# A change to a kernel

A Trainium2 kernel in raw Bass. Each change is traced through the code before it is run; then its result is given, and at the end why.

## The inputs

From the reference program:

~~~python
D_MODEL = 1024
BATCH = 1
SEQ = 256
DEPTH = 2
DEC_BATCH = 8
DEC_SEQ = 1
PAST_LEN = 256
PAGE_SIZE = 128
N_HEADS = 16
HEAD_DIM = D_MODEL // N_HEADS
MOBA_BLOCK = 256
MOBA_TOPK = 3
QUERY_CHUNK = 64
CONV_WIDTH = 31
D_FF = 2816
N_EXPERTS = 8
MOE_TOPK = 2
D_FF_EXPERT = 3584
EXPERT_GROUP = 128
N_ATTN_LAYERS = (DEPTH + 1) // 2
N_CONV_LAYERS = DEPTH // 2
LN_EPS = 1e-5
DEEPNORM_ALPHA = (2 * DEPTH) ** 0.25
DEEPNORM_BETA = (8 * DEPTH) ** -0.25
kernel_name = 'moba_conformer_moe_decoder_step'
~~~

The reference program's inputs, by name, type and shape:

~~~text
x_prompt: float32 [1, 256, 1024]
x_sample: float32 [8, 1, 1024]
cache_k: float32 [1, 20, 128, 16, 64]
cache_v: float32 [1, 20, 128, 16, 64]
state_conv: float32 [1, 8, 30, 1024]
page_table: int32 [8, 2]
c_prompt: float32 [1, 1024]
c_sample: float32 [8, 1024]
ada_w: float32 [2, 1024, 6144]
ada_b: float32 [2, 6144]
ln_g: float32 [2, 2, 1024]
ln_b: float32 [2, 2, 1024]
attn_w_qkv: float32 [1, 1024, 3072]
attn_w_o: float32 [1, 1024, 1024]
conv_w_pw1: float32 [1, 1024, 2048]
conv_b_pw1: float32 [1, 2048]
conv_w_dw: float32 [1, 31, 1024]
conv_b_dw: float32 [1, 1024]
conv_ln_g: float32 [1, 1024]
conv_ln_b: float32 [1, 1024]
conv_w_pw2: float32 [1, 1024, 1024]
conv_b_pw2: float32 [1, 1024]
ffn_w1: float32 [1, 1024, 2816]
ffn_w3: float32 [1, 1024, 2816]
ffn_w2: float32 [1, 2816, 1024]
moe_w_router: float32 [1, 1024, 8]
moe_b_router: float32 [1, 8]
moe_w1: float32 [1, 8, 1024, 3584]
moe_w3: float32 [1, 8, 1024, 3584]
moe_w2: float32 [1, 8, 3584, 1024]
~~~

## The kernel

This version passes the check below. Parts that the changes do not touch are left out, as marked.

~~~python
from contextlib import ExitStack
import concourse.bass as bass
from concourse import mybir
F32 = mybir.dt.float32
F32R = mybir.dt.float32r
I32 = mybir.dt.int32
U32 = mybir.dt.uint32
ALU = mybir.AluOpType
ACT = mybir.ActivationFunctionType
AX = mybir.AxisListType
P = 128
D = 1024
# ... lines 13 to 15 left out
T = TP + NS
# ... lines 17 to 23 left out
NE = 8
FE = 3584
SMALL = 64
COLUMNS = 3 * NE
MAX_SMALL = NE
MAX_LARGE = 2 * T // (SMALL + 1)
LIST = MAX_SMALL + MAX_LARGE + 2
# ... lines 31 to 45 left out
CHUNKS = ((0, 2), (2, 2), (4, 2), (6, 1))
NCH = len(CHUNKS)
WBUF = 3
# ... lines 49 to 60 left out
LAST_W3 = [EXPERT_SLOTS.index(("w3", p, 2 * CHUNKS[p][1] - 1)) for p in range(NCH)]
TURN_AT = [n + 2 for n in LAST_W3]
Y_AT = (2, 5)
GATE_AT, GATE_ROWS_AT, NEXT_AT, GATHER_AT = 10, 24, 24, ES - 5
def build(nc, x_prompt, x_sample, cache_k, cache_v, state_conv, page_table, c_prompt, c_sample,
# ... lines 66 to 70 left out
    with ctx:
        def sb(name, shape, dt=F32, at=ctx):
            return at.enter_context(nc.sbuf_tensor(name, shape, dt))
        sems = {}
        def ev(name):
            if name not in sems:
                sems[name] = ctx.enter_context(nc.semaphore(name))
            return sems[name]
# ... lines 79 to 83 left out
        w_hi_all = sb("w_hi", [P, WBUF * SLOTW], F32R)
        w_lo_all = sb("w_lo", [P, WBUF * SLOTW], F32R)
# ... lines 86 to 93 left out
        before = sb("before", [P, P])
        iota_slot = sb("iota_slot", [P, P])
        iota_e = sb("iota_e", [P, NE])
        iota_place = sb("iota_place", [P, LIST])
        column_v = sb("column_v", [P, COLUMNS])
        expert_v = sb("expert_v", [P, COLUMNS])
# ... lines 100 to 105 left out
        wr = sb("wr", [P, KC, NE])
        br = sb("br", [1, NE])
        pages_sb = sb("pages_sb", [1, NS * PAGES], I32)
# ... lines 109 to 184 left out
        moe = ExitStack()
        x_s = sb("x_s", [P, KC, 2, SMALL], F32R, at=moe)
        x_m = sb("x_m", [P, 2, KC, P], F32R, at=moe)
        g_buf = sb("g_buf", [P, 2, SLOTW], F32R, at=moe)
        h_rows = sb("h_rows", [P, 2, 1024], at=moe)
        g_cols = sb("g_cols", [P, 512], at=moe)
        sel_s = sb("sel_s", [P, 3, 3 * SMALL], F32R, at=moe)
        sel_m = sb("sel_m", [P, 3, P], F32R, at=moe)
        joint = sb("joint", [P, SMALL], at=moe)
        iota_twice = sb("iota_twice", [P, P], at=moe)
        iota_mid = sb("iota_mid", [P, 3 * SMALL], at=moe)
        logit = sb("logit", [P, 3, NE], at=moe)
        top = sb("top", [P, 3, 8], at=moe)
        topi = sb("topi", [P, 3, 8], U32, at=moe)
        topf = sb("topf", [P, 3, 2], at=moe)
        dif = sb("dif", [P, 3], at=moe)
        edif = sb("edif", [P, 3], at=moe)
        gts = sb("gts", [P, 3, 2], at=moe)
        oh = sb("oh", [P, 2, 3, NE], at=moe)
        sel = sb("sel", [P, 3, NE], at=moe)
# ... lines 205 to 210 stand in the diff
        over = sb("over", [P, 5, NE], at=moe)
        base_s = sb("base_s", [P, NE], at=moe)
        listed = sb("listed", [P, COLUMNS], at=moe)
        scan = sb("scan", [P, 2, 2 * COLUMNS], at=moe)
        place = sb("place", [P, COLUMNS], at=moe)
        at_place = sb("at_place", [P, LIST, COLUMNS], at=moe)
        at_value = sb("at_value", [P, LIST, COLUMNS], at=moe)
        n_items = sb("n_items", [P, 4], I32, at=moe)
# ... lines 219 to 224 stand in the diff
        h_tok_lo.append(sb("h_tok_lo2", [P, D], F32R, at=moe)[:, :])
        hflat = hT[:, :, :].rearrange("p c t -> p (c t)")
        out_sb = hflat[:, 0:D]
        gsel_t = hflat[:, D:D + 384].rearrange("p (i n) -> p i n", i=3)
        gs = hflat[:, D + 384:D + 384 + T]
        y_rows = [ring[:, i, 0:D] for i in range(3)]
        moe.close()
# ... lines 232 to 277 left out
        index = {s[0]: n for n, s in enumerate(stream)}
# ... lines 279 to 292 left out
        def slot_of(name, w=256):
            return ring[:, index[name] % RING, :].rearrange("p (k n) -> p k n", n=w)
        def wait_slot(eng, name):
            n = index[name]
            eng.wait_ge(slot_sem[n % RING], loaded[n])
        psum_filled, psum_drained = ev("psum_filled"), ev("psum_drained")
# ... lines 299 to 317 stand in the diff
            c = slice((n % WBUF) * SLOTW, (n % WBUF + 1) * SLOTW)
            return w_hi_all[:, c], w_lo_all[:, c]
        h1_b, h3_b, out_b, t_b = (banks[:, i:i + 2, :] for i in (0, 2, 4, 6))
# ... lines 321 to 325 left out
        class Steps:
            def __init__(self, eng, sem):
                self.eng, self.sem, self.n, self.open = eng, sem, {}, {}
# ... lines 329 to 334 left out
            def add(self, sem, by):
                self.settle()
                self.eng.sem_inc(sem, by)
                self.n[id(sem)] = self.n.get(id(sem), 0) + by
            def reach(self, behind):
                self.eng.wait_ge(self.sem, self.n[id(self.sem)] - behind)
            def settle(self):
                for key, sem in self.open.items():
                    self.eng.wait_ge(sem, self.n[key])
                self.open = {}
            def announce(self, name):
                self.settle()
                self.eng.sem_inc(ev(name), 1)
        @block_.tensor
        def _(pe):
# ... lines 350 to 358 left out
            def slot_done(name):
                used[index[name]] = (psum_filled, len(order))
# ... lines 361 to 366 left out
            def dense(slots, x_hi, x_lo, behind=None):
                for s in slots:
                    wait_split(s)
                    for m in range(2):
# ... lines 371 to 377 left out
                        if behind is not None:
                            behind(s, m)
# ... lines 380 to 417 left out
            def mean_behind(i, z):
                def behind(s, m):
                    n = behind.n
                    behind.n += 1
                    if n >= 2:
                        mean_chunk(i, z, n - 2)
                behind.n = 0
                return behind
# ... lines 426 to 549 left out
            behind = mean_behind(1, zT)
# ... lines 551 to 609 left out
            behind = mean_behind(3, zT)
            dense([("p2", 0)], h_hi, h_lo, behind)
            while pending:
                ada_turn()
            dense([("p2", j) for j in range(1, 4)], h_hi, h_lo, behind)
# ... lines 615 to 635 left out
            pe.sem_inc(ev("moe_units_used"), WBUF)
            def rows_small(w):
                pe.wait_ge(ev("small_sel_ready"), w + 1)
                for b in range(2):
                    for h, c0 in ((h_tok_hi, SMALL), (h_tok_lo, 0)):
                        for i, (t0, tn) in enumerate(TILES):
                            mm = pe.matmul(banks[:, b, :], sel_s[0:tn, i, c0:c0 + P], h[i][0:tn, b * 512:(b + 1) * 512],
                                           start=(c0 > 0 and i == 0), stop=(c0 == 0 and i == 2))
                mm.then_inc(ev("small_rows_filled"), 1)
            def cols_small(w):
                pe.wait_ge(ev("small_rows_kept"), w + 1)
                for k in range(KC):
                    mm = pe.transpose(banks[:, 2 + k // 4, k % 4 * P:(k % 4 + 1) * P], h_rows[:, 0, k * P:(k + 1) * P], ident[:, :])
                mm.then_inc(ev("small_x_filled"), 1)
            def rows_large(d):
                pe.wait_ge(ev("large_sel_ready"), d + 1)
                for n, h in enumerate((h_tok_hi, h_tok_lo)):
                    for b in range(2):
                        for i, (t0, tn) in enumerate(TILES):
                            mm = pe.matmul(banks[:, 2 * n + b, :], sel_m[0:tn, i, :], h[i][0:tn, b * 512:(b + 1) * 512],
                                           start=(i == 0), stop=(i == 2))
                    mm.then_inc(ev("large_rows_filled"), 1)
            def cols_large(d):
                for n in range(2):
                    pe.wait_ge(ev("large_rows_kept"), 2 * d + n + 1)
                    for k in range(KC):
                        mm = pe.transpose(banks[:, 2 * n + k // 4, k % 4 * P:(k % 4 + 1) * P], h_rows[:, n, k * P:(k + 1) * P], ident[:, :])
                    mm.then_inc(ev("large_x_filled"), 1)
            def y_part(w, part):
                if part == 0:
                    pe.wait_ge(ev("moe_out_kept"), w + 1)
                    pe.wait_ge(ev("moe_gs_kept"), w + 1)
                    pe.wait_ge(ev("moe_y_zeroed"), 1)
                else:
                    pe.wait_ge(ev("moe_y_added"), 4 * w + 2)
                for k in range(4 * part, 4 * part + 4):
                    mm = pe.matmul(y_bank(k), out_sb[:, k * P:(k + 1) * P], gs[:, :], start=True, stop=True)
                mm.then_inc(ev("moe_y_filled"), 1)
            def gate_rows(w):
                pe.wait_ge(ev("moe_gsel_ready"), w + 1)
                for i, (t0, tn) in enumerate(TILES):
                    mm = pe.transpose(banks[:, 7, t0:t0 + tn], gsel_t[0:tn, i, :], ident[0:tn, 0:tn])
                mm.then_inc(ev("moe_gs_filled"), 1)
            def turn_small(w, p):
                pe.wait_ge(ev("moe_h3_kept"), NCH * w + p + 1)
# ... lines 681 to 685 left out
            def turn_large(w, p):
                pe.wait_ge(ev("moe_h3_kept"), NCH * w + p + 1)
# ... lines 688 to 695 left out
            def unit(w, n, x_passes, g_passes):
# ... lines 697 to 700 left out
                if kind == "w2":
                    if part == 0:
                        pe.wait_ge(ev("moe_g_lo_ready"), NCH * w + p + 1)
                    last = 2 * wide - 1
                    for t in (2 * part, 2 * part + 1):
                        for b in range(2):
                            c = slice((t % 2) * 1024 + b * 512, (t % 2) * 1024 + (b + 1) * 512)
                            for i, (g, y) in enumerate(g_passes(p, t, hi[:, c], lo[:, c])):
                                mm = pe.matmul(out_b[:, b, :], g, y, start=(p == 0 and t == 0 and i == 0),
                                               stop=(p == NCH - 1 and t == 2 * last + 1 and i == len(g_passes(p, t, hi, lo)) - 1),
# ... lines 711 to 728 left out
                return (g, hi), (g, lo)
            def x_large(k, hi, lo):
                return (x_m[:, 0, k, :], hi), (x_m[:, 0, k, :], lo), (x_m[:, 1, k, :], hi)
# ... lines 732 to 748 stand in the diff
                                pe.wait_ge(ev("moe_y_added"), 4 * w)
                        turn_small(w, TURN_AT.index(n))
                    if n == GATE_ROWS_AT:
                        pe.wait_ge(ev("moe_g_lo_ready"), NCH * w + 2)
                        gate_rows(w)
# ... lines 754 to 763 stand in the diff
                    if n in (8, 20, 32):
                        pe.wait_ge(ev("moe_h1_kept"), NCH * w + 1 + (8, 20, 32).index(n))
                    if n in (12, 24, 34):
# ... lines 767 to 773 stand in the diff
                        turn_large(w, TURN_AT.index(n))
                    if n == GATE_ROWS_AT:
                        pe.wait_ge(ev("moe_g_lo_ready"), NCH * w + 2)
                        gate_rows(w)
                    if n == LAST_W3[2] + 1:
                        pe.wait_ge(ev("moe_gs_kept"), w + 1)
                    if n == GATHER_AT:
                        rows_large(d + 1)
                    if n == GATHER_AT + 1:
# ... lines 783 to 794 stand in the diff
            for half in range(2):
                pe.wait_ge(ev("y_ready"), half + 1)
                for i, (t0, tn) in enumerate(TILES):
# ... lines 798 to 802 left out
        def _(act):
# ... lines 804 to 816 left out
            def split(name):
                q, n = split_no[name], index[name]
# ... lines 819 to 841 left out
            def exps(c):
                for hh in range(2):
                    act.wait_ge(ev("scores_ready"), 2 * c + hh + 1)
                    for i, cols in enumerate((slice(0, P), slice(P, 384))):
                        k = 2 * hh + i
                        last = act.activation(P_p[:, hh, cols], S_p[:, hh, cols], ACT.Exp, bias=st_p[:, 4 + k:5 + k],
                                              scale=0.125, accum_out=st_p[:, 8 + k:9 + k])
                        last.then_inc(ev("exps_ready"), 1)
# ... lines 850 to 911 left out
            for half in range(2):
                act.wait_ge(ev("conv_normed"), half + 1)
                for c in range(4 * half, 4 * half + 4):
                    last = act.activation(hT[:, c, :], ydw[:, c, :], ACT.Silu, scale=prm[:, PRM_CLG + c:PRM_CLG + c + 1],
                                          bias=prm[:, PRM_CLB + c:PRM_CLB + c + 1])
                    last.then_inc(ev("conv_silu_ready"), 1)
# ... lines 918 to 935 left out
            def keep_rows_small(w):
                act.wait_ge(ev("small_rows_filled"), w + 1)
                act.copy(h_rows[:, 0, :], flat(h1_b)).then_inc(ev("small_rows_kept"), 1)
            def keep_small(w):
                act.wait_ge(ev("small_x_filled"), w + 1)
                act.copy(x_s[:, :, :, :].rearrange("p k s n -> p (k s n)"), flat(h3_b)).then_inc(ev("small_x_ready"), 1)
            def keep_rows_large(d):
                for n, b in enumerate((h1_b, h3_b)):
                    act.wait_ge(ev("large_rows_filled"), 2 * d + n + 1)
                    act.copy(h_rows[:, n, :], flat(b)).then_inc(ev("large_rows_kept"), 1)
            def keep_large(d):
                for n, b in enumerate((h1_b, h3_b)):
                    act.wait_ge(ev("large_x_filled"), 2 * d + n + 1)
                    act.copy(x_m[:, n, :, :].rearrange("p k n -> p (k n)"), flat(b)).then_inc(ev("large_x_ready"), 1)
            def keep_out(w):
                act.wait_ge(ev("moe_units_used"), ES * w + WBUF + ES)
# ... lines 952 to 963 stand in the diff
                            if not first or p:
                                act.wait_ge(ev("moe_gT_filled"), 2 * (NCH * w + p))
                            act.copy(h_rows[:, 0, 0:512 * wide], flat(h1_b)[:, 0:512 * wide]).then_inc(ev("moe_h1_kept"), 1)
                        if n == LAST_W3[p] + WBUF:
                            used(w, LAST_W3[p])
                            act.copy(h_rows[:, 1, 0:512 * wide], flat(h3_b)[:, 0:512 * wide]).then_inc(ev("moe_h3_kept"), 1)
                        if n == TURN_AT[p] + WBUF:
# ... lines 971 to 988 stand in the diff
                            act.wait_ge(ev("moe_gT_filled"), 2 * (NCH * w + p))
                            act.activation(h_rows[:, 0, 0:512 * wide], flat(h1_b)[:, 0:512 * wide], ACT.Silu).then_inc(ev("moe_h1_kept"), 1)
                        if n == TURN_AT[p] + WBUF:
                            act.wait_ge(ev("moe_gT_filled"), 2 * (NCH * w + p) + 2)
                            act.copy(g_buf[:, p % 2, 0:512 * wide], flat(t_b)[:, 0:512 * wide]).then_inc(ev("moe_g_hi_ready"), 1)
                            if p == NCH - 1:
                                keep_rows_large(d + 1)
                keep_large(d + 1)
            for n in range(WBUF):
# ... lines 998 to 1008 stand in the diff
                for i, (t0, tn) in enumerate(TILES):
                    act.copy(y_rows[i][0:tn, half * 512:(half + 1) * 512], see(("y", half, i))[0:tn, :]).then_inc(ev("y_tok_ready"), 1)
        @block_.vector
        def _(dve):
# ... lines 1013 to 1028 left out
            def ada_turn():
# ... lines 1030 to 1032 left out
                bias = prm[:, layer * 48 + 4 * j:layer * 48 + 4 * j + 4].unsqueeze(2).to_broadcast([P, 4, 9])
# ... lines 1034 to 1044 left out
            def split(name):
                q, n = split_no[name], index[name]
                size = stream[n][1][0][1]
                for u in range(UNITS):
# ... lines 1049 to 1051 left out
                    dve.tensor_tensor(w_lo[:, i, 0:e - o], ring[:, n % RING, o:e], w_hi[:, i, 0:e - o].bitcast(F32),
                                      ALU.subtract).then_inc(ev("w_lo_ready"), 1)
# ... lines 1054 to 1057 left out
            def low_halves(i, half):
                c = slice(4 * half, 4 * half + 4)
                dve.wait_ge(ev("h_hi_ready"), 2 * i + half + 1)
                step(dve.tensor_tensor(h_lo[:, c, :], hT[:, c, :], h_hi[:, c, :].bitcast(F32), ALU.subtract))
# ... lines 1062 to 1075 left out
            def fuse(g, b, layer, k):
                scale, shift = (adaT[:, layer, kk * KC:(kk + 1) * KC, :] for kk in (k + 1, k))
                settle()
                for out, v in ((fuse_a, g), (fuse_b, b)):
                    step(dve.tensor_tensor(out[:, :, :], scale, prm[:, v:v + KC].unsqueeze(2).to_broadcast([P, KC, 9]), ALU.mult))
                settle()
                step(dve.tensor_tensor(fuse_b[:, :, :], fuse_b[:, :, :], shift, ALU.add))
            def norm_modulate(n, z, g, b, i, beside=()):
                rstd_ready(n, z)
                for half in range(2):
                    s = slice(4 * half, 4 * half + 4)
                    step(dve.tensor_tensor(z[:, s, :], z[:, s, :], rstd[:, :].unsqueeze(1).to_broadcast([P, 4, T]), ALU.mult))
# ... lines 1088 to 1112 left out
            def rstd_ready(i, z):
# ... lines 1114 to 1116 left out
                for part in range(PARTS):
                    c = slice(part * KC // PARTS, (part + 1) * KC // PARTS)
                    step(dve.tensor_tensor(z[:, c, :], z[:, c, :], mean.unsqueeze(1).to_broadcast([P, KC // PARTS, T]), ALU.subtract),
# ... lines 1120 to 1134 left out
            step(dve.tensor_reduce(slope8_c, t16, AX.X, ALU.add))
# ... lines 1136 to 1203 left out
            for c in range(KC):
# ... lines 1205 to 1222 left out
                drained(dve.tensor_tensor(h_lo[:, c, 0:TP], bk[:, 0:TP], h_hi[:, c, 0:TP].bitcast(F32), ALU.subtract))
# ... lines 1224 to 1274 left out
            drained(dve.tensor_tensor(h_lo[:, :, TP:T], bk, h_hi[:, :, TP:T].bitcast(F32), ALU.subtract))
# ... lines 1276 to 1374 left out
            for c in (slice(0, 4), slice(4, 8)):
                step(dve.tensor_tensor(ydw[:, c, :], ydw[:, c, :], rstd[:, :].unsqueeze(1).to_broadcast([P, 4, T]), ALU.mult))
# ... lines 1377 to 1396 left out
            def lower(w, n):
                dve.wait_ge(ev("moe_hi_ready"), ES * w + n + 1)
                hi, lo = w_unit(n)
                dve.tensor_tensor(lo, ring[:, pos_of(n), :], hi.bitcast(F32), ALU.subtract).then_inc(ev("moe_lo_ready"), 1)
            dve.wait_ge(ev("u_stored"), 32)
            step(dve.memset(logit[:, :, :], 0.0))
            step(dve.memset(rank_w[:, :, :], -1.0))
# ... lines 1404 to 1414 left out
            step(dve.tensor_tensor(dif[:, :], top[:, :, 1], top[:, :, 0], ALU.subtract))
# ... lines 1416 to 1418 left out
            for k in range(2):
                for i in range(3):
                    step(dve.tensor_scalar(oh[:, k, i, :], iota_e[:, :], topf[:, i, k:k + 1], None, ALU.is_equal))
# ... lines 1422 to 1431 left out
            for i in range(3):
                step(dve.tensor_scalar(gate_w[:, i, 0:NE], oh[:, 0, i, :], gts[:, i, 0:1], None, ALU.mult))
            settle()
            for i in range(3):
                step(dve.scalar_tensor_tensor(gate_w[:, i, 0:NE], oh[:, 1, i, :], gts[:, i, 1:2], gate_w[:, i, 0:NE],
                                              ALU.mult, ALU.add))
            settle()
            for g in range(1, 3):
                step(dve.tensor_copy(gate_w[:, :, g * NE:(g + 1) * NE], gate_w[:, :, 0:NE]))
            for i, (t0, tn) in enumerate(TILES):
                for half in range(2):
# ... lines 1443 to 1445 left out
                    drained(dve.tensor_tensor(h_tok_lo[i][0:tn, cols], bk[0:tn, :], h_tok_hi[i][0:tn, cols].bitcast(F32), ALU.subtract))
            bk = take("ranks")
            for i, (t0, tn) in enumerate(TILES):
                step(dve.scalar_tensor_tensor(rank_w[0:tn, i, 0:NE], bk[0:tn, 8 * i:8 * i + 8], 1.0, sel[0:tn, i, :],
                                              ALU.add, ALU.mult))
            settle()
            for i, (t0, tn) in enumerate(TILES):
                step(dve.tensor_scalar(rank_w[0:tn, i, 0:NE], rank_w[0:tn, i, 0:NE], -1.0, None, ALU.add))
            drained(dve.tensor_copy(cnt[:, :], bk[:, 24:32]))
            settle()
            small_step = ev("moe_small_step")
            dve.tensor_copy(rank_c[:, :], rank_w[:, :, 0]).then_inc(small_step, 1)
            dve.wait_ge(small_step, 1)
            dve.wait_ge(ev("moe_constants_ready"), 1)
            for i in range(3):
                last = dve.tensor_scalar(sel_s[:, i, :], iota_mid[:, :], rank_c[:, i:i + 1], None, ALU.is_equal)
            last.then_inc(ev("small_sel_ready"), 1)
            for n in range(WBUF):
# ... lines 1464 to 1466 left out
            step(dve.tensor_scalar(cnt[:, 0:1], cnt[:, 0:1], float(-SMALL), None, ALU.add))
            step(dve.tensor_scalar(rank_w[:, :, 0], rank_w[:, :, 0], float(-SMALL), None, ALU.add))
            settle()
            for i, least in enumerate((0, SMALL, P, P + SMALL, 2 * P)):
                step(dve.tensor_scalar(over[:, i, :], cnt[:, :], float(least), None, ALU.is_gt))
            settle()
            step(dve.tensor_tensor(listed[:, 0:NE], over[:, 0, :], over[:, 1, :], ALU.subtract))
            step(dve.tensor_tensor(base_s[:, :], over[:, 1, :], over[:, 3, :], ALU.add))
            step(dve.tensor_copy(listed[:, NE:2 * NE], over[:, 1, :]))
            step(dve.tensor_copy(listed[:, 2 * NE:3 * NE], over[:, 3, :]))
            step(dve.tensor_scalar(rank_w[:, :, 2 * NE:3 * NE], rank_w[:, :, 0:NE], float(-P), None, ALU.add))
            step(dve.tensor_copy(rank_w[:, :, NE:2 * NE], rank_w[:, :, 0:NE]))
            settle()
            step(dve.tensor_tensor(listed[:, 0:NE], listed[:, 0:NE], over[:, 2, :], ALU.add))
            step(dve.tensor_scalar(base_s[:, :], base_s[:, :], float(P), None, ALU.mult))
            settle()
            step(dve.tensor_tensor(listed[:, 0:NE], listed[:, 0:NE], over[:, 3, :], ALU.subtract))
            step(dve.tensor_tensor(rank_w[:, :, 0:NE], rank_w[:, :, 0:NE],
                                   base_s[:, :].unsqueeze(1).to_broadcast([P, 3, NE]), ALU.subtract))
            settle()
            step(dve.tensor_tensor(listed[:, 0:NE], listed[:, 0:NE], over[:, 4, :], ALU.add))
            settle()
            step(dve.tensor_copy(scan[:, 0, COLUMNS:], listed[:, :]))
            settle()
            a = 0
            while 1 << a < COLUMNS:
                step(dve.tensor_tensor(scan[:, 1 - a % 2, COLUMNS:], scan[:, a % 2, COLUMNS:],
                                       scan[:, a % 2, COLUMNS - (1 << a):2 * COLUMNS - (1 << a)], ALU.add))
                settle()
                a += 1
            total = scan[:, a % 2, COLUMNS:]
            n_all, n_small = total[:, COLUMNS - 1:COLUMNS], total[:, NE - 1:NE]
            step(dve.tensor_copy(n_items[:, 0:1], n_small))
# ... lines 1500 to 1505 stand in the diff
            settle()
# ... lines 1507 to 1539 stand in the diff
                dve.wait_ge(ev("moe_y_filled"), 2 * w + part + 1)
                for b in range(2):
                    k = 4 * part + 2 * b
                    dve.tensor_tensor(zT[:, k:k + 2, :], zT[:, k:k + 2, :], banks[:, 4 + 2 * b:6 + 2 * b, 0:T], ALU.add)\
                       .then_inc(ev("moe_y_added"), 1)
# ... lines 1545 to 1574 stand in the diff
                        if n == min(TURN_AT[p] + WBUF + 1, ES - 2):
                            dve.wait_ge(ev("moe_g_hi_ready"), NCH * w + p + 1)
# ... lines 1577 to 1600 stand in the diff
                            dve.wait_ge(ev("moe_units_used"), ES * w + WBUF + LAST_W3[p] + 1)
                            dve.wait_ge(ev("moe_h1_kept"), NCH * w + p + 1)
                            dve.tensor_tensor(rows, rows, flat(h3_b)[:, 0:512 * wide], ALU.mult).then_inc(ev("moe_h3_kept"), 1)
                        if n == min(TURN_AT[p] + WBUF + 1, ES - 2):
# ... lines 1605 to 1615 stand in the diff
            step(dve.tensor_tensor(t8[:, :, :], zT[:, :, TP:T], adaT[:, 1, 5 * KC:6 * KC, 1:9], ALU.mult))
            settle()
            for c in range(KC):
                step(dve.scalar_tensor_tensor(zT[:, c, 0:TP], zT[:, c, 0:TP], col(1, 5, c), xT[:, c, 0:TP], ALU.mult, ALU.add))
                step(dve.tensor_tensor(zT[:, c, TP:T], xT[:, c, TP:T], t8[:, c, :], ALU.add), ev("ln_chunk_ready"))
            rstd_ready(4, zT[:, :, :])
            for half in range(2):
                s = slice(4 * half, 4 * half + 4)
                step(dve.tensor_tensor(zT[:, s, :], zT[:, s, :], rstd[:, :].unsqueeze(1).to_broadcast([P, 4, T]), ALU.mult))
# ... lines 1625 to 1630 left out
        def _(sp):
# ... lines 1632 to 1660 left out
            for n, (_name, loads, _who) in enumerate(stream):
                ring_free(n)
                for at, width, kn, src, page in loads:
                    if page is None:
                        dst = ring[:, n % RING, at:at + width].rearrange("p (k n) -> p k n", k=kn)
                    else:
                        seq, g = page
                        if (seq, g) not in phys_of:
                            sp.wait_ge(ev("pages_loaded"), 16)
                            i = seq * PAGES + g
                            phys_of[seq, g] = sp.value_load(pages_sb[0:1, i:i + 1], min_val=0, max_val=src.shape[0] - 1)
                        phys = phys_of[seq, g]
                        dst = ring[:, n % RING, at:at + width]
                        src = src[bass.ds(phys, 1)].rearrange("o s h d -> (o s) (h d)")
                    sp.dma_start(dst, src).then_inc(slot_sem[n % RING], 16)
            def expert_load(e, s):
                kind, p, part = EXPERT_SLOTS[s]
                j, wide = CHUNKS[p]
                if kind == "w2":
                    f0 = j * 512 + part * 256
                    src = moe_w2[0][bass.ds(e, 1), f0:f0 + 256, :].rearrange("o (k p) n -> p (o k) n", p=P)
                else:
                    w = moe_w1 if kind == "w1" else moe_w3
                    rows = SLOTW // (512 * wide) * P
                    src = w[0][bass.ds(e, 1), part * rows:(part + 1) * rows, j * 512:(j + wide) * 512].rearrange("o (k p) n -> p (o k) n", p=P)
# ... lines 1686 to 1697 left out
            n_more = sp.value_load(n_items[0:1, 3:4], min_val=0, max_val=LIST)
            with sp.Fori(0, LIST - 1) as i:
                with sp.If(n_more > i):
                    e = sp.value_load(expert_of[0:1, bass.ds(i, 1)], min_val=0, max_val=NE - 1)
# ... lines 1702 to 1712 left out
        def _(pool):
# ... lines 1714 to 1725 left out
            do(pool.iota(iota_slot[:, :], pattern=[[1, P]], base=0, channel_multiplier=0, allow_small_or_imprecise_dtypes=True))
            do(pool.iota(iota_e[:, :], pattern=[[1, NE]], base=0, channel_multiplier=0, allow_small_or_imprecise_dtypes=True))
            do(pool.iota(iota_place[:, :], pattern=[[1, LIST]], base=0, channel_multiplier=0, allow_small_or_imprecise_dtypes=True))
            do(pool.iota(column_v[:, :], pattern=[[1, COLUMNS]], base=0, channel_multiplier=0, allow_small_or_imprecise_dtypes=True))
            do(pool.iota(expert_v[:, :], pattern=[[0, 3], [1, NE]], base=0, channel_multiplier=0, allow_small_or_imprecise_dtypes=True))
            do(pool.memset(eps_t[:, :], EPS))
            for q0, kn, at in ((0, P, 0), (P, TP, P)):
                d = dist_p[:, at:at + kn]
                do(pool.iota(d, pattern=[[1, kn]], base=-q0, channel_multiplier=-1, allow_small_or_imprecise_dtypes=True))
                do(pool.affine_select(out=d, in_=d, compare_op=ALU.is_ge, fill=MASKED, base=q0, pattern=[[-1, kn]],
                                      channel_multiplier=1))
            do(pool.iota(dist_s, pattern=[[1, PAST]], base=-PAST, channel_multiplier=0, allow_small_or_imprecise_dtypes=True))
# ... lines 1738 to 1808 left out
~~~

## The check

Each version is built for the chip and then run in the instruction-level simulator with its race detector on. The run must end, and the outputs must be finite and agree with the reference within bounds. A version can fail by a data race, a semaphore race, a deadlock, NaN or inf, wrong values, a read of memory that it has not written, or a refusal by the build. The simulator fills memory that was never written with NaN and refuses most reads of bytes that still belong to an earlier tile.

## Change 1, to the kernel above

~~~diff
--- before.py
+++ after.py
@@ -205,6 +205,7 @@
         rank_w = sb("rank_w", [P, 3, COLUMNS + 1], at=moe)
         gate_w = sb("gate_w", [P, 3, COLUMNS + 1], at=moe)
         rank_c = sb("rank_c", [P, 3], at=moe)
+        rank_m = sb("rank_m", [P, 3], at=moe)
         gate_c = sb("gate_c", [P, 3], at=moe)
         rank_n = sb("rank_n", [P, 3], at=moe)
         cnt = sb("cnt", [P, NE], at=moe)
@@ -219,6 +220,10 @@
         column_of = sb("column_of", [P, LIST], I32, at=moe)
         expert_of = sb("expert_of", [P, LIST], I32, at=moe)
         list_f = sb("list_f", [P, 2, LIST], at=moe)
+        turns = sb("turns", [P, 2, COLUMNS], at=moe)
+        at_f = sb("at_f", [P, 2, LIST], at=moe)
+        at_item = sb("at_item", [P, 2, LIST], I32, at=moe)
+        counts_f = sb("counts_f", [P, 2], at=moe)
         h_tok_hi = [h_hi[:, :, :].rearrange("p c t -> p (c t)")[:, i * D:(i + 1) * D] for i in range(2)]
         h_tok_lo = [h_lo[:, :, :].rearrange("p c t -> p (c t)")[:, i * D:(i + 1) * D] for i in range(2)]
         h_tok_hi.append(sb("h_tok_hi2", [P, D], F32R, at=moe)[:, :])
@@ -299,19 +304,19 @@
         order = []
         where = {}
         block_ = ctx.enter_context(nc.Block())
-        def items(eng, first, small, between, large):
+        def items(eng, first, small, large):
             first()
             eng.wait_ge(ev("moe_list_ready"), 1)
             n_small = eng.value_load(n_items[0:1, 0:1], min_val=0, max_val=MAX_SMALL)
-            with eng.Fori(0, MAX_SMALL) as d:
+            n_large = eng.value_load(n_items[0:1, 1:2], min_val=0, max_val=MAX_LARGE)
+            with eng.Fori(0, max(MAX_SMALL, MAX_LARGE)) as d:
                 with eng.If(n_small > d):
-                    small(d)
+                    behind = eng.value_load(at_item[0:1, 0, bass.ds(d, 1)], min_val=0, max_val=LIST - 1)
+                    small(d + 1, behind + 1, behind=behind)
                 eng.nop()
-            between(eng.value_load(n_items[0:1, 0:1], min_val=0, max_val=MAX_SMALL))
-            n_large = eng.value_load(n_items[0:1, 1:2], min_val=0, max_val=MAX_LARGE)
-            with eng.Fori(0, MAX_LARGE) as d:
                 with eng.If(n_large > d):
-                    large(d, eng.value_load(n_items[0:1, 0:1], min_val=0, max_val=MAX_SMALL))
+                    behind = eng.value_load(at_item[0:1, 1, bass.ds(d, 1)], min_val=0, max_val=LIST - 1)
+                    large(d, behind + 1, behind)
                 eng.nop()
             return eng.value_load(n_items[0:1, 3:4], min_val=0, max_val=LIST)
         def w_unit(n):
@@ -732,17 +737,17 @@
             def g_large(p, t, hi, lo):
                 g, g_low = g_buf[:, p % 2, t * P:(t + 1) * P], g_buf[:, p % 2, 1024 + t * P:1024 + (t + 1) * P]
                 return (g, hi), (g, lo), (g_low, hi)
-            def small(w, first=False):
+            def small(d, w, first=False, behind=0):
                 for n in range(ES):
                     if n == 0:
-                        pe.wait_ge(ev("small_x_ready"), w + 1)
+                        pe.wait_ge(ev("small_x_ready"), d + 1)
                     if n in (8, 20, 32):
                         pe.wait_ge(ev("moe_h1_kept"), NCH * w + 1 + (8, 20, 32).index(n))
                     if n in (12, 24, 34):
                         pe.wait_ge(ev("moe_h3_kept"), NCH * w + 1 + (12, 24, 34).index(n))
                     unit(w, n, x_small, g_small)
                     if n in Y_AT and not first:
-                        y_part(w - 1, Y_AT.index(n))
+                        y_part(behind, Y_AT.index(n))
                     if n in TURN_AT:
                         if n == TURN_AT[0]:
                             if not first:
@@ -754,10 +759,14 @@
                     if n == LAST_W3[2] + 1:
                         pe.wait_ge(ev("moe_gs_kept"), w + 1)
                     if n == GATHER_AT:
-                        rows_small(w + 1)
+                        rows_small(d + 1)
                     if n == GATHER_AT + 1:
-                        cols_small(w + 1)
-            def large(d, w):
+                        cols_small(d + 1)
+                if first:
+                    pe.wait_ge(ev("small_x_ready"), 2)
+                    rows_large(0)
+                    cols_large(0)
+            def large(d, w, behind):
                 for n in range(ES):
                     if n == 0:
                         pe.wait_ge(ev("large_x_ready"), 2 * d + 2)
@@ -767,7 +776,7 @@
                         pe.wait_ge(ev("moe_h3_kept"), NCH * w + 1 + (12, 24, 34).index(n))
                     unit(w, n, x_large, g_large)
                     if n in Y_AT:
-                        y_part(w - 1, Y_AT.index(n))
+                        y_part(behind, Y_AT.index(n))
                     if n in TURN_AT:
                         if n == TURN_AT[0]:
                             pe.wait_ge(ev("moe_y_added"), 4 * w)
@@ -783,12 +792,7 @@
                         cols_large(d + 1)
             rows_small(0)
             cols_small(0)
-            def between(n_small):
-                pe.wait_ge(ev("small_x_ready"), n_small + 2)
-                rows_large(0)
-                cols_large(0)
-            last = items(pe, lambda: small(0, first=True), lambda d: small(d + 1), between,
-                         lambda d, n_small: large(d, n_small + d + 1))
+            last = items(pe, lambda: small(0, 0, first=True), small, large)
             y_part(last, 0)
             y_part(last, 1)
             norm(4, zT, hT, range(KC))
@@ -952,12 +956,12 @@
                 act.copy(out_sb, flat(out_b)).then_inc(ev("moe_out_kept"), 1)
             def used(w, n):
                 act.wait_ge(ev("moe_units_used"), ES * w + WBUF + n + 1)
-            def small(w, first=False):
+            def small(d, w, first=False, behind=0):
                 for n in range(ES):
                     if not first or n >= WBUF:
                         cast(w, n)
                     if n == WBUF - 1 and not first:
-                        keep_out(w - 1)
+                        keep_out(behind)
                     for p, (j, wide) in enumerate(CHUNKS):
                         if n == LAST_W1[p] + WBUF:
                             used(w, LAST_W1[p])
@@ -971,18 +975,21 @@
                             act.wait_ge(ev("moe_gT_filled"), 2 * (NCH * w + p) + 1)
                             act.activation(g_cols[:, 0:256 * wide], t_b[:, 0, 0:256 * wide], ACT.Silu).then_inc(ev("moe_silu_ready"), 1)
                             if p == NCH - 1:
-                                keep_rows_small(w + 1)
+                                keep_rows_small(d + 1)
                         if n == min(TURN_AT[p] + WBUF + 1, ES - 2):
-                            act.wait_ge(ev("moe_g_ready"), NCH * w + p + 1)
+                            act.wait_ge(ev("moe_g_ready"), NCH * d + p + 1)
                             g = g_buf[:, p % 2, 0:512 * wide].rearrange("p (t s n) -> p t s n", s=2, n=SMALL)
                             act.copy(g[:, :, 0, :], g_cols[:, 0:256 * wide].rearrange("p (t n) -> p t n", n=SMALL))\
                                .then_inc(ev("moe_g_hi_ready"), 1)
-                keep_small(w + 1)
-            def large(d, w):
+                keep_small(d + 1)
+                if first:
+                    keep_rows_large(0)
+                    keep_large(0)
+            def large(d, w, behind):
                 for n in range(ES):
                     cast(w, n)
                     if n == WBUF - 1:
-                        keep_out(w - 1)
+                        keep_out(behind)
                     for p, (j, wide) in enumerate(CHUNKS):
                         if n == LAST_W1[p] + WBUF:
                             used(w, LAST_W1[p])
@@ -998,11 +1005,7 @@
                 cast(0, n)
             keep_rows_small(0)
             keep_small(0)
-            def between(n_small):
-                keep_rows_large(0)
-                keep_large(0)
-            last = items(act, lambda: small(0, first=True), lambda d: small(d + 1), between,
-                         lambda d, n_small: large(d, n_small + d + 1))
+            last = items(act, lambda: small(0, 0, first=True), small, large)
             keep_out(last)
             norm(4, zT[:, :, :], hT[:, :, :])
             for half in range(2):
@@ -1500,6 +1503,8 @@
             step(dve.tensor_tensor(n_items[:, 1:2], n_all, n_small, ALU.subtract))
             step(dve.tensor_scalar(n_items[:, 2:3], n_all, 1.0, None, ALU.add))
             step(dve.tensor_copy(n_items[:, 3:4], n_all))
+            step(dve.tensor_copy(counts_f[:, 0:1], n_small))
+            step(dve.tensor_tensor(counts_f[:, 1:2], n_all, n_small, ALU.subtract))
             step(dve.tensor_tensor(place[:, :], total, listed[:, :], ALU.mult))
             settle()
             step(dve.tensor_scalar(place[:, :], place[:, :], -1.0, None, ALU.add))
@@ -1507,33 +1512,64 @@
             step(dve.tensor_tensor(at_place[:, :, :], iota_place[:, :].unsqueeze(2).to_broadcast([P, LIST, COLUMNS]),
                                    place[:, :].unsqueeze(1).to_broadcast([P, LIST, COLUMNS]), ALU.is_equal))
             settle()
-            for k, value in ((0, column_v), (1, expert_v)):
-                step(dve.tensor_tensor(at_value[:, :, :], at_place[:, :, :],
-                                       value[:, :].unsqueeze(1).to_broadcast([P, LIST, COLUMNS]), ALU.mult))
-                settle()
-                step(dve.tensor_reduce(list_f[:, k, :], at_value[:, :, :], AX.X, ALU.add))
-                settle()
+            step(dve.tensor_tensor(at_value[:, :, :], at_place[:, :, :],
+                                   column_v[:, :].unsqueeze(1).to_broadcast([P, LIST, COLUMNS]), ALU.mult))
+            step(dve.tensor_scalar(at_f[:, 0, :], iota_place[:, :], counts_f[:, 1:2], None, ALU.min))
+            step(dve.tensor_scalar(at_f[:, 1, :], iota_place[:, :], 1.0, counts_f[:, 0:1], ALU.add, ALU.min))
+            step(dve.tensor_scalar(turns[:, 0, 0:NE], place[:, 0:NE], counts_f[:, 1:2], None, ALU.min))
+            step(dve.tensor_scalar(turns[:, 1, :], place[:, :], counts_f[:, 0:1], None, ALU.subtract))
+            settle()
+            step(dve.tensor_reduce(list_f[:, 0, :], at_value[:, :, :], AX.X, ALU.add))
+            step(dve.tensor_tensor(at_f[:, 0, :], at_f[:, 0, :], iota_place[:, :], ALU.add))
+            step(dve.tensor_tensor(at_f[:, 1, :], at_f[:, 1, :], iota_place[:, :], ALU.add))
+            step(dve.tensor_scalar(turns[:, 0, NE:COLUMNS], turns[:, 1, NE:COLUMNS], 1.0, counts_f[:, 0:1], ALU.add, ALU.min))
+            settle()
+            step(dve.tensor_tensor(place[:, 0:NE], place[:, 0:NE], turns[:, 0, 0:NE], ALU.add))
+            step(dve.tensor_tensor(turns[:, 0, NE:COLUMNS], turns[:, 0, NE:COLUMNS], turns[:, 1, NE:COLUMNS], ALU.add))
+            settle()
+            step(dve.tensor_copy(place[:, NE:COLUMNS], turns[:, 0, NE:COLUMNS]))
+            step(dve.tensor_scalar(at_f[:, :, :], at_f[:, :, :], float(LIST - 1), None, ALU.min))
+            settle()
+            step(dve.tensor_scalar(turns[:, 1, :], listed[:, :], 1024.0, -1024.0, ALU.mult, ALU.add))
+            settle()
+            step(dve.tensor_tensor(place[:, :], place[:, :], turns[:, 1, :], ALU.add))
+            settle()
+            step(dve.tensor_tensor(at_place[:, :, :], iota_place[:, :].unsqueeze(2).to_broadcast([P, LIST, COLUMNS]),
+                                   place[:, :].unsqueeze(1).to_broadcast([P, LIST, COLUMNS]), ALU.is_equal))
+            settle()
+            step(dve.tensor_tensor(at_value[:, :, :], at_place[:, :, :],
+                                   expert_v[:, :].unsqueeze(1).to_broadcast([P, LIST, COLUMNS]), ALU.mult))
+            settle()
+            step(dve.tensor_reduce(list_f[:, 1, :], at_value[:, :, :], AX.X, ALU.add))
+            settle()
+            step(dve.tensor_copy(at_item[:, :, :], at_f[:, :, :]))
             step(dve.tensor_copy(column_of[:, :], list_f[:, 0, :]))
             step(dve.tensor_copy(expert_of[:, :], list_f[:, 1, :]))
             announce("moe_list_ready")
-            def select_small(w):
-                dve.wait_ge(ev("small_rows_filled"), w)
-                c = dve.value_load(column_of[0:1, bass.ds(w - 1, 1)], min_val=0, max_val=COLUMNS - 1)
+            def column(at):
+                return dve.value_load(column_of[0:1, bass.ds(at, 1)], min_val=0, max_val=COLUMNS - 1)
+            def small_at(d):
+                return d - 1
+            def large_at(d):
+                return dve.value_load(n_items[0:1, 0:1], min_val=0, max_val=MAX_SMALL) + d
+            def select_small(d):
+                dve.wait_ge(ev("small_rows_filled"), d)
+                c = column(small_at(d))
                 dve.tensor_copy(rank_c[:, :], rank_w[:, :, bass.ds(c, 1)].rearrange("p i o -> p (i o)")).then_inc(small_step, 1)
-                dve.wait_ge(small_step, 2 * w + 1)
+                dve.wait_ge(small_step, 2 * d + 1)
                 for i in range(3):
                     last = dve.tensor_scalar(sel_s[:, i, :], iota_mid[:, :], rank_c[:, i:i + 1], None, ALU.is_equal)
                 last.then_inc(ev("small_sel_ready"), 1)
-            def select_large(d, w):
-                c = dve.value_load(column_of[0:1, bass.ds(w - 1, 1)], min_val=0, max_val=COLUMNS - 1)
-                dve.tensor_copy(rank_c[:, :], rank_w[:, :, bass.ds(c, 1)].rearrange("p i o -> p (i o)")).then_inc(ev("moe_large_step"), 1)
+            def select_large(d):
+                c = column(large_at(d))
+                dve.tensor_copy(rank_m[:, :], rank_w[:, :, bass.ds(c, 1)].rearrange("p i o -> p (i o)")).then_inc(ev("moe_large_step"), 1)
                 dve.wait_ge(ev("moe_large_step"), 2 * d + 1)
                 for i in range(3):
-                    last = dve.tensor_scalar(sel_m[:, i, :], iota_slot[:, :], rank_c[:, i:i + 1], None, ALU.is_equal)
+                    last = dve.tensor_scalar(sel_m[:, i, :], iota_slot[:, :], rank_m[:, i:i + 1], None, ALU.is_equal)
                 last.then_inc(ev("large_sel_ready"), 1)
-            def gated(iota):
+            def gated(iota, rank):
                 for i in range(3):
-                    last = dve.tensor_scalar(gsel_t[:, i, :], iota[:, :], rank_c[:, i:i + 1], gate_c[:, i:i + 1],
+                    last = dve.tensor_scalar(gsel_t[:, i, :], iota[:, :], rank[:, i:i + 1], gate_c[:, i:i + 1],
                                              ALU.is_equal, ALU.mult)
                 last.then_inc(ev("moe_gsel_ready"), 1)
             def add_y(w, part):
@@ -1545,30 +1581,32 @@
             def keep_gates(w):
                 dve.wait_ge(ev("moe_gs_filled"), w + 1)
                 dve.tensor_copy(gs, banks[:, 7, 0:T]).then_inc(ev("moe_gs_kept"), 1)
-            def small(w, first=False):
+            def small(d, w, first=False, behind=0):
                 for n in range(ES):
                     if not first or n >= WBUF:
                         lower(w, n)
                     if not first and n in (Y_AT[0] + WBUF, Y_AT[1] + WBUF):
-                        add_y(w - 1, (n - WBUF) // Y_AT[1])
+                        add_y(behind, (n - WBUF) // Y_AT[1])
                     if n == GATE_AT:
                         if first:
                             dve.tensor_copy(gate_c[:, :], gate_w[:, :, 0]).then_inc(small_step, 1)
                             dve.wait_ge(small_step, 2)
                         else:
                             dve.wait_ge(ev("moe_gs_filled"), w)
-                            c = dve.value_load(column_of[0:1, bass.ds(w - 1, 1)], min_val=0, max_val=COLUMNS - 1)
+                            c = column(small_at(d))
                             dve.tensor_copy(gate_c[:, :], gate_w[:, :, bass.ds(c, 1)].rearrange("p i o -> p (i o)")).then_inc(small_step, 1)
-                            dve.wait_ge(small_step, 2 * w + 2)
-                        gated(iota_twice)
+                            dve.wait_ge(small_step, 2 * d + 2)
+                        gated(iota_twice, rank_c)
                     if n == GATE_ROWS_AT + WBUF:
                         keep_gates(w)
                     if n == NEXT_AT:
                         dve.wait_ge(ev("moe_gsel_ready"), w + 1)
-                        select_small(w + 1)
+                        select_small(d + 1)
+                        if first:
+                            select_large(0)
                     for p, (j, wide) in enumerate(CHUNKS):
                         if n == TURN_AT[p] + WBUF:
-                            dve.wait_ge(ev("moe_silu_ready"), NCH * w + p + 1)
+                            dve.wait_ge(ev("moe_silu_ready"), NCH * d + p + 1)
                             dve.wait_ge(ev("moe_gT_filled"), 2 * (NCH * w + p) + 2)
                             dve.tensor_tensor(g_cols[:, 0:256 * wide], g_cols[:, 0:256 * wide], t_b[:, 1, 0:256 * wide], ALU.mult)\
                                .then_inc(ev("moe_g_ready"), 1)
@@ -1577,24 +1615,24 @@
                             g = g_buf[:, p % 2, 0:512 * wide].rearrange("p (t s n) -> p t s n", s=2, n=SMALL)
                             dve.tensor_tensor(g[:, :, 1, :], g_cols[:, 0:256 * wide].rearrange("p (t n) -> p t n", n=SMALL),
                                               g[:, :, 0, :].bitcast(F32), ALU.subtract).then_inc(ev("moe_g_lo_ready"), 1)
-            def large(d, w):
+            def large(d, w, behind):
                 for n in range(ES):
                     lower(w, n)
                     if n in (Y_AT[0] + WBUF, Y_AT[1] + WBUF):
-                        add_y(w - 1, (n - WBUF) // Y_AT[1])
+                        add_y(behind, (n - WBUF) // Y_AT[1])
                     if n == GATE_AT:
                         dve.wait_ge(ev("moe_gs_filled"), w)
-                        c = dve.value_load(column_of[0:1, bass.ds(w - 1, 1)], min_val=0, max_val=COLUMNS - 1)
+                        c = column(large_at(d))
                         dve.tensor_copy(gate_c[:, :], gate_w[:, :, bass.ds(c, 1)].rearrange("p i o -> p (i o)"))\
                            .then_inc(ev("moe_large_step"), 1)
                         dve.wait_ge(ev("moe_large_step"), 2 * d + 2)
-                        gated(iota_slot)
+                        gated(iota_slot, rank_m)
                     if n == GATE_ROWS_AT + WBUF:
                         keep_gates(w)
                     if n == NEXT_AT:
                         dve.wait_ge(ev("moe_gsel_ready"), w + 1)
                         dve.wait_ge(ev("large_rows_filled"), 2 * d + 2)
-                        select_large(d + 1, w + 1)
+                        select_large(d + 1)
                     for p, (j, wide) in enumerate(CHUNKS):
                         rows = h_rows[:, 0, 0:512 * wide]
                         if n == LAST_W3[p] + WBUF:
@@ -1605,11 +1643,7 @@
                             dve.wait_ge(ev("moe_g_hi_ready"), NCH * w + p + 1)
                             dve.tensor_tensor(g_buf[:, p % 2, 1024:1024 + 512 * wide], flat(t_b)[:, 0:512 * wide],
                                               g_buf[:, p % 2, 0:512 * wide].bitcast(F32), ALU.subtract).then_inc(ev("moe_g_lo_ready"), 1)
-            def between(n_small):
-                dve.wait_ge(ev("moe_gsel_ready"), n_small + 1)
-                select_large(0, n_small + 1)
-            last = items(dve, lambda: small(0, first=True), lambda d: small(d + 1), between,
-                         lambda d, n_small: large(d, n_small + d + 1))
+            last = items(dve, lambda: small(0, 0, first=True), small, large)
             add_y(last, 0)
             add_y(last, 1)
             dve.drain()
~~~

### Trace

1. The diff, hunk by hunk.
 - Allocation adds `rank_m`, `turns`, `at_f`, `at_item`, `counts_f`.
 - `items` gets one `Fori` that alternates a small and a large item, with `behind` loaded from `at_item`.
 - PE `small`/`large` split the per-kind index d from the global index w. `rows_large(0)` and `cols_large(0)` move to the end of the first item.
 - ACT gets the same split; `moe_g_ready` becomes d-based; `keep_rows_large(0)`/`keep_large(0)` move.
 - DVE list code adds counts, turn positions and a second `at_place`.
 - DVE selection gives large items `rank_m`; `moe_silu_ready` becomes d-based; `select_large(0)` moves into the first item's `NEXT_AT`.
 - `between` disappears on all three engines.

2. Space. Per partition: `rank_m` 12 bytes and `counts_f` 8. `turns` is 2·24·4 = 192. From `pattern=[[1, kn]]` over `(P, TP, P)` with 384 columns, TP is 256 and T is 264. `MAX_LARGE` = 528//65 = 8 and LIST = 18, so `at_f` and `at_item` are 144 each. That is 500 bytes before padding. The full total cannot be formed.

3. Is the global index right? With S smalls and L larges after the first item, the small at trip d follows 1 + d + min(d, L) items, so w−1 = d + min(d, L). `at_f[:, 0, :]` is min(iota, count 1) plus iota, with count 1 = L: equal. The large at trip d follows 1 + min(d+1, S) + d, and `at_f[:, 1, :]` is min(iota+1, S) + iota: equal. With S=2, L=3, smalls get w 1, 3 and larges 2, 4, 5. The loop has max(8, 8) = 8 trips, enough for either kind.

4. Does `expert_of` follow that order? A small place p becomes p + min(p, L). A large place becomes q = p − S, then q + min(q+1, S). These match step 3. Unlisted columns receive listed·1024 − 1024 = −1024 and match no place. SP still walks `expert_of` by i up to `n_items[3]`, now in execution order. `column_of` keeps the old order, and `small_at(d)` = d−1 and `large_at(d)` = S + d index that order. The largest read is 8 + 8 = 16, below 18.

5. Hazards in the list arithmetic. `counts_f` is stepped before the `settle()` ahead of `place − 1`. The first `at_place` reads `place`, then a `settle()` precedes any rewrite of it. `turns[:, 1, :]` is overwritten only after two settles beyond its last read. `at_value` is reduced to `list_f[:, 0]` before the second fill, with settles between. `at_item` is copied before `announce("moe_list_ready")`, which settles, and every engine waits on that semaphore before loading it. Mixed operands such as `1.0, counts_f[:, 0:1]` are an fp32 immediate and an fp32 `[P, 1]` pointer; the Trainium skill's DVE scalar page allows either kind of scalar.

6. Which counters may use d? `moe_silu_ready` and `moe_g_ready` are incremented only inside `small`, four per small item, so NCH·d + p + 1 is exact. `moe_h1_kept`, `moe_h3_kept`, `moe_gT_filled`, `moe_g_hi_ready` and `moe_g_lo_ready` come from both kinds and keep w. `small_step` goes 1, 2 in the first item, then 3 for select 1 (2·1+1) and 4 for its gate (2·1+2). `moe_large_step` goes 1 at `select_large(0)`, 2 at its gate, 3 at select 1. No mismatch.

7. Does a large item destroy what the next small prepared? `rank_c` set at small d's `NEXT_AT` must survive until small d+1's `gated(iota_twice, rank_c)`. The intervening large writes only `rank_m`. `sel_s`/`sel_m` and `x_s`/`x_m` are separate too. `gate_c` and `gsel_t` are shared, but are rewritten after `moe_gs_filled` ≥ w.

8. The removed `between`. PE's `wait_ge(small_x_ready, n_small + 2)` becomes 2 in the first item: `keep_small(0)` and `keep_small(1)` give exactly 2, so banks 2 and 3 are drained before `rows_large(0)`. DVE's `moe_gsel_ready` wait is now w + 1 = 1 at `NEXT_AT`, just before. `large_at(0)` loads `n_items` on DVE before `items` waits, but the announcement's settle on the same engine has covered it. Can the first item stall? DVE issues `select_large(0)` without needing the PE gather, PE then gathers, and ACT keeps after `keep_small(1)`. No cycle.

9. The new transition, large to small. `cols_large(d+1)` leaves banks 0 to 3 waiting for ACT's `keep_large(d+1)`. The next small's opening wait `small_x_ready` ≥ d+1 was met a whole item ago. Could PE's first w1 matmul overwrite bank 0 while ACT still reads it? ACT issues `keep_large(d+1)` before the next item's `cast(w, 0)`. DVE's `lower` waits `moe_hi_ready` ≥ ES·w + 1 from that cast, and PE needs those split weights. The exact wait in `unit` is left out. ACT is strict FIFO by the Trainium skill's TensorE page, and existing code already lets one trailing increment stand for earlier instructions (`last.then_inc(ev("small_sel_ready"), 1)` after three writes). Thus the cast's increment follows the bank reads.

10. Small to large in the middle: `large_x_ready` ≥ 2d+2 may be old, while `keep_small(d+1)` reads banks 2 and 3. The same cast follows it on ACT. `h_rows` is safe because the keepers wait on `large_x_filled` or `small_x_filled`, which PE raises after all earlier turns.

11. Other shared storage. `g_buf[:, p % 2]` changes layout between kinds, hi/lo interleaved against halves. Its next writer at p=0 follows `moe_gT_filled` of the new item, which PE raises after the old item's w2 matmuls. `out_sb` and `gs` for item w−1 are drained by `y_part(behind, ...)`, and `moe_y_added` ≥ 4·w precedes the turn on banks 6 and 7. These rest on w alone and do not care which kind came before.

12. The end. `last` is `n_items[3]` = S + L, the index of the final item since the first has index 0. `keep_out(last)` waits on all ES units of it. Surplus gathers read zero-filled list entries or a valid column, hence finite data, and are never consumed.

13. Weighing: index, expert order, counters and buffers agree. The riskiest access is PE's first write to banks 0 and 1 after a large item. It is closed by `cast(w, n)` following `keep_large(d + 1)` on ACT, through `dve.wait_ge(ev("moe_hi_ready"), ES * w + n + 1)`. The forecast is a pass, with the unprinted wait in `unit` as the remaining doubt.

Verdict before the run: it passes the check (chance of passing: 77 in 100).

### Result

The version passed the check.

## Why change 1 passed

A near version deadlocked:

~~~text
DeadlockException: Deadlock detected!
simulate(): machine quiescent with 22 timeline(s) still parked — deadlock:
  Core 0: ACT waits for DVE, DVE waits for ACT.
  The program has branches, so an instruction said to be still to come may never run.
  Core 0: ACT is stuck at I-7728 (TensorCopy, kernel.py:982): moe_g_ready
~~~

From that version to this one:

~~~diff
--- before.py
+++ after.py
@@ -978,5 +978,5 @@
                                 keep_rows_small(d + 1)
                         if n == min(TURN_AT[p] + WBUF + 1, ES - 2):
-                            act.wait_ge(ev("moe_g_ready"), NCH * w + p + 1)
+                            act.wait_ge(ev("moe_g_ready"), NCH * d + p + 1)
                             g = g_buf[:, p % 2, 0:512 * wide].rearrange("p (t s n) -> p t s n", s=2, n=SMALL)
                             act.copy(g[:, :, 0, :], g_cols[:, 0:256 * wide].rearrange("p (t n) -> p t n", n=SMALL))\
@@ -1607,5 +1607,5 @@
                     for p, (j, wide) in enumerate(CHUNKS):
                         if n == TURN_AT[p] + WBUF:
-                            dve.wait_ge(ev("moe_silu_ready"), NCH * w + p + 1)
+                            dve.wait_ge(ev("moe_silu_ready"), NCH * d + p + 1)
                             dve.wait_ge(ev("moe_gT_filled"), 2 * (NCH * w + p) + 2)
                             dve.tensor_tensor(g_cols[:, 0:256 * wide], g_cols[:, 0:256 * wide], t_b[:, 1, 0:256 * wide], ALU.mult)\
~~~

The change interleaves the two kinds, so a small item's place d among smalls no longer equals its place w among all items. The easiest break was a semaphore that only small items raise but that is counted by w. The increments of `moe_silu_ready` (ACT) and `moe_g_ready` (DVE) stand only inside `small`, once per chunk, NCH = 4 per item. `act.wait_ge(ev("moe_g_ready"), NCH * d + p + 1)` and the matching `moe_silu_ready` wait therefore use d. Counters that both kinds raise, such as `moe_gT_filled`, keep w.

The near version differs only in these two waits. With two smalls after the first item and a large between them, the second of these has d = 2 and w = 3. ACT's Silu raises `moe_silu_ready` to 9; DVE then wants 13 and cannot reach the multiply that raises `moe_g_ready`, which stays at 8. ACT wants `moe_g_ready` at 13. The message shows ACT stuck there and ACT and DVE waiting on each other; that DVE stands at `moe_silu_ready` is likely, as its wait is not named.

In the kernel before the change all smalls ran first, so d equalled w and `NCH * w` was right. The rule comes from the code: a threshold must count only the increments made on its semaphore up to and including the awaited one.

The trace in hindsight. The forecast was right. Step 6 decided it: `moe_silu_ready` and `moe_g_ready` are raised only in `small`, four per item, so the thresholds need d. Step 9 rests on the wait in `unit`, which is left out, and argues ACT's trailing increment from a DVE example. Step 11 rests on the left-out bodies of the turns. The pass shows that no race was found there in the simulated run; for the chip it settles nothing.

To carry over. When a loop that ran all items of one kind and then all of another is made to alternate them, check for every semaphore which kinds raise it, and count its waits by the per-kind index if only one kind does.
